# A change to a kernel

A Trainium2 kernel in raw Bass for eight cores. Each change is traced through the code before it is run; then its result is given, and at the end why.

## The inputs

From the reference program:

~~~python
D_MODEL = 2048
BATCH = 4
SEQ = 2048
DEPTH = 1
DEC_BATCH = 128
DEC_SEQ = 4
N_META = 16
CONV_W = 4
D_LRU = D_MODEL
LRU_HEADS = 16
LRU_HEAD_DIM = D_LRU // LRU_HEADS
LRU_C = 8.0
D_SSD = D_MODEL
SSD_HEAD_DIM = 64
SSD_HEADS = D_SSD // SSD_HEAD_DIM
SSD_GROUPS = 4
SSD_STATE = 128
SSD_CHUNK = 128
D_BC = SSD_GROUPS * SSD_STATE
D_CONV_SSD = D_SSD + 2 * D_BC
D_MIX = D_LRU + D_SSD
D_IN_PROJ = 2 * D_LRU + D_SSD + D_CONV_SSD + SSD_HEADS
D_FF = 4 * D_MODEL
EPS = 1e-6
def setup_inputs(seed: int = 0) -> dict:
    key = jax.random.key(seed)
    ks = jax.random.split(key, 32)
    f32 = jnp.float32
    def nrm(k, shape, scale):
        return jax.random.normal(k, shape, f32) * scale
    a0 = jax.random.uniform(ks[10], (DEPTH, D_LRU), f32, 0.9, 0.999)
    s = a0 ** (1.0 / LRU_C)
    lru_lambda = jnp.log(s) - jnp.log1p(-s)
    dt0 = jnp.exp(jax.random.uniform(ks[14], (DEPTH, SSD_HEADS), f32, np.log(1e-3), np.log(1e-1)))
    dt_bias = dt0 + jnp.log(-jnp.expm1(-dt0))
    return {
        "x_prompt": nrm(ks[0], (BATCH, SEQ, D_MODEL), 1.0),
        "x_sample": nrm(ks[1], (DEC_BATCH, DEC_SEQ, D_MODEL), 1.0),
        "state_lru_h": nrm(ks[2], (DEPTH, DEC_BATCH, D_LRU), 0.5),
        "state_lru_conv": nrm(ks[3], (DEPTH, DEC_BATCH, CONV_W - 1, D_LRU), 1.0),
        "state_ssd": nrm(ks[4], (DEPTH, DEC_BATCH, SSD_HEADS, SSD_HEAD_DIM, SSD_STATE), 0.1),
        "state_ssd_conv": nrm(ks[5], (DEPTH, DEC_BATCH, CONV_W - 1, D_CONV_SSD), 1.0),
        "meta_tokens": nrm(ks[6], (N_META, D_MODEL), 1.0),
        "g_mix": 1.0 + nrm(ks[7], (DEPTH, D_MODEL), 0.02),
        "w_in": nrm(ks[8], (DEPTH, D_MODEL, D_IN_PROJ), D_MODEL ** -0.5),
        "conv_lru_w": nrm(ks[9], (DEPTH, CONV_W, D_LRU), CONV_W ** -0.5),
        "conv_lru_b": nrm(ks[11], (DEPTH, D_LRU), 0.02),
        "lru_wa": nrm(ks[12], (DEPTH, LRU_HEADS, LRU_HEAD_DIM, LRU_HEAD_DIM), LRU_HEAD_DIM ** -0.5),
        "lru_ba": nrm(ks[13], (DEPTH, LRU_HEADS, LRU_HEAD_DIM), 0.02),
        "lru_wx": nrm(ks[15], (DEPTH, LRU_HEADS, LRU_HEAD_DIM, LRU_HEAD_DIM), LRU_HEAD_DIM ** -0.5),
        "lru_bx": nrm(ks[16], (DEPTH, LRU_HEADS, LRU_HEAD_DIM), 0.02),
        "lru_lambda": lru_lambda,
        "g_lru_out": 1.0 + nrm(ks[17], (DEPTH, D_LRU), 0.02),
        "conv_ssd_w": nrm(ks[18], (DEPTH, CONV_W, D_CONV_SSD), CONV_W ** -0.5),
        "conv_ssd_b": nrm(ks[19], (DEPTH, D_CONV_SSD), 0.02),
        "dt_bias": dt_bias,
        "a_log": jnp.log(jax.random.uniform(ks[20], (DEPTH, SSD_HEADS), f32, 1.0, 16.0)),
        "d_skip": 1.0 + nrm(ks[21], (DEPTH, SSD_HEADS), 0.1),
        "g_ssd_out": 1.0 + nrm(ks[22], (DEPTH, D_SSD), 0.02),
        "w_out": nrm(ks[23], (DEPTH, D_MIX, D_MODEL), D_MIX ** -0.5),
        "g_mlp": 1.0 + nrm(ks[24], (DEPTH, D_MODEL), 0.02),
        "w_up": nrm(ks[25], (DEPTH, D_MODEL, D_FF), D_MODEL ** -0.5),
        "w_down": nrm(ks[26], (DEPTH, D_FF, D_MODEL), D_FF ** -0.5),
        "g_final": 1.0 + nrm(ks[27], (D_MODEL,), 0.02),
    }
~~~

## The kernel

This version passes the check below. Parts that the changes do not touch are left out, as marked.

~~~python
import numpy as np
import concourse.bass as bass
import concourse.mybir as mybir
from concourse.bass_utils import run_bass_kernel_spmd
from contextlib import ExitStack
F32 = mybir.dt.float32
BF16 = mybir.dt.bfloat16
AF = mybir.ActivationFunctionType
ALU = mybir.AluOpType
MUL, ADD, SUB = ALU.mult, ALU.add, ALU.subtract
D = 2048
NPRE = 1040
# ... lines 13 to 16 left out
C_CSW, C_CSB, C_GSSD, C_DSK, C_DTB, C_ALOG, C_FLAG, C_GFIN, NCOLS = 176, 272, 296, 312, 328, 329, 330, 336, 352
PW, TW = 347, 364
PT = [(0, PW), (PW, PW), (2 * PW, NPRE - 2 * PW)]
MT = [(0, TW), (TW, TW), (2 * TW, TW)]
TT = [(0, TW), (TW, TW), (2 * TW, NU - 2 * TW)]
# ... lines 22 to 27 left out
def round_list(part):
    if part == 0:
        return [(k, 0, t) for k in "PM" for t in ("B", 0, 1)] + [("DP", 0, 0), ("DM", 0, 0)] + \
               [(k, 0, t) for t in (2, 3) for k in "PM"] + [("M", 0, "C")]
    z = [("Z", part - 1, j) for j in range(4)]
    if part < 4:
        return z + [(k, part, t) for t in ("B", 0, 1, 2, 3) for k in "PM"] + [("M", part, "C")]
# ... lines 35 to 37 left out
ROUNDS = [round_list(p) for p in range(6)]
JOBS = [[(key, ti) for key in r for ti in range(3)] for r in ROUNDS]
ORDER = [key for r in ROUNDS for key in r]
HEAD0 = 12
def slab_key(key):
    kind, g, t = key
    return ("x" if kind in "PM" else kind, g, t)
SLAB_ORDER, LAST_USE, CONV_AFTER, CONV_NO, P_NO, M_NO = [], {}, {}, {}, {}, {}
for _i, _key in enumerate(ORDER):
# ... lines 47 to 51 left out
    if _key[0] == "P":
        P_NO[_key] = len(P_NO)
    if _key[0] == "M":
        M_NO[_key] = len(M_NO)
# ... lines 56 to 64 stand in the diff
PRE_N = [None] + [[12 + (11 * c) // 3 for c in range(9)]] * 3 + [[12 + 9 * (c // 2) + 4 * (c % 2) for c in range(9)]]
POST_N = [None] + [[n + 2 for n in PRE_N[1]]] * 3 + [[n + 2 for n in PRE_N[4]]]
SEG_N = [None] + [[9] + [n + 1 for n in PRE_N[p][:-1]] for p in range(1, 5)]
EXP_N = [None] + [[n + (1 - n) % 3 for n in SEG_N[p]] for p in range(1, 5)]
# ... lines 69 to 77 left out
def w_tile(k):
    kind, g, t = SLAB_ORDER[k]
# ... lines 80 to 86 left out
    return {"B": 64 + g, "C": 68 + g}.get(t, 48 + 4 * g + (t if t in (0, 1, 2, 3) else 0))
def ssd_channel(g, t):
    return {"B": 16 + g, "C": 20 + g}.get(t, 4 * g + (t if t in (0, 1, 2, 3) else 0))
# ... lines 90 to 92 left out
    def ev(self, *name):
        self.n += self.step
        self.at[name] = self.n
        return self.handle, self.step
class Waits:
    def __init__(self, engine):
        self.engine, self.seen = engine, {}
    def wait_ge(self, sem, *name):
        if self.engine is None or sem is None:
            return
        value = sem.at[name]
        if self.seen.get(sem, 0) < value:
            self.seen[sem] = value
            self.engine.wait_ge(sem.handle, value)
# ... lines 107 to 120 left out
def build():
    nc = bass.Bass("TRN2", target_bir_lowering=False)
    def din(name, shape, dt=F32):
        return nc.dram_tensor(name, list(shape), dt, kind="ExternalInput").ap()
    def dout(name, shape, dt=F32):
        return nc.dram_tensor(name, list(shape), dt, kind="ExternalOutput").ap()
# ... lines 127 to 153 left out
    with ExitStack() as st:
        NAR = 106400
        arena_t = st.enter_context(nc.sbuf_tensor("arena", [128, NAR], BF16))
# ... lines 157 to 164 left out
        PE, AC, DV, PO = sem("pe_done"), sem("act_done"), sem("dve_done"), sem("pool_done")
# ... lines 166 to 185 left out
        def stage(pe, act, dve, pool, sp):
# ... lines 187 to 194 left out
            with nc.Block() as block:
                @block.tensor
                def _(e):
                    pe(e, Waits(e))
                @block.scalar
                def _(e):
                    act(e, Waits(e))
                @block.vector
                def _(e):
                    dve(e, Waits(e))
                @block.gpsimd
                def _(e):
                    pool(e, Waits(e))
                @block.sync
                def _(e):
                    sp(e, Waits(e))
        class Arena:
            def __init__(self):
                self.off = 0
            def alloc(self, shape, dt):
                n = int(np.prod(shape[1:]))
                nb = n * (2 if dt == F32 else 1)
                off = (self.off + 31) // 32 * 32
                assert off + nb <= NAR, ("arena overflow", off, nb)
                v = arena_t[:, off:off + nb]
                if dt == F32:
                    v = v.bitcast(F32)
                if shape[0] < 128:
                    v = v[0:shape[0]]
                if len(shape) == 3:
                    v = v.rearrange("p (a b) -> p a b", a=shape[1])
                elif len(shape) == 4:
                    v = v.rearrange("p (a b c) -> p a b c", a=shape[1], b=shape[2])
                self.off = off + nb
                return v
            def alloc2(self, shape, dt):
                return [self.alloc(shape, dt) for _ in range(2)]
        A = Arena()
        cols = A.alloc([128, NCOLS], F32)
# ... lines 234 to 249 left out
        PH_BASE = A.off
# ... lines 251 to 258 left out
        def const_pool(e, w):
# ... lines 260 to 262 left out
            for name, t_, n in (("idb", ident_b, 128), ("idf", ident_f, 32)):
                e.memset(t_, 1.0).then_inc(*PO.ev(name, 0))
                w.wait_ge(PO, name, 0)
                e.affine_select(out=t_, in_=t_, pattern=[[-1, n]], compare_op=ALU.is_equal, fill=0.0, base=0,
                                channel_multiplier=1).then_inc(*PO.ev(name, 1))
            e.memset(mask, 1.0).then_inc(*PO.ev("mk", 0))
            w.wait_ge(PO, "mk", 0)
            e.affine_select(out=mask, in_=mask, pattern=[[1, 128]], compare_op=ALU.is_ge, fill=0.0, base=0,
                            channel_multiplier=-1).then_inc(*PO.ev("mk", 1))
            e.memset(mask_s, 1.0).then_inc(*PO.ev("ms", 0))
            w.wait_ge(PO, "ms", 0)
            e.affine_select(out=ms3, in_=ms3, pattern=[[4, 16], [1, 4]], compare_op=ALU.is_ge, fill=0.0, base=0,
                            channel_multiplier=-1).then_inc(*PO.ev("ms", 1))
            w.wait_ge(PO, "ms", 1)
            e.affine_select(out=ms3, in_=ms3, pattern=[[-4, 16], [0, 4]], compare_op=ALU.is_ge, fill=0.0, base=0,
                            channel_multiplier=1).then_inc(*PO.ev("ms", 2))
            e.memset(seqmask, 1.0).then_inc(*PO.ev("sq", 0))
            w.wait_ge(PO, "sq", 0)
            e.affine_select(out=seqmask, in_=seqmask, pattern=[[-4, 16]], compare_op=ALU.is_ge, fill=0.0, base=0,
                            channel_multiplier=1).then_inc(*PO.ev("sq", 1))
            w.wait_ge(PO, "sq", 1)
            e.affine_select(out=seqmask, in_=seqmask, pattern=[[4, 16]], compare_op=ALU.is_ge, fill=0.0, base=3,
                            channel_multiplier=-1).then_inc(*PO.ev("sq", 2))
        def const_act(e, w):
            w.wait_ge(C_IN, "cols")
            e.activation(out=cneg, in_=cols[:, C_LAM:C_LAM + 16], func=AF.Exp, scale=-1.0).then_inc(*AC.ev("cn0"))
            e.activation(out=acol, in_=cols[0:32, C_ALOG:C_ALOG + 1], func=AF.Exp).then_inc(*AC.ev("ac0"))
            w.wait_ge(AC, "cn0")
            e.activation(out=cneg, in_=cneg, func=AF.Ln, bias=1.0, scale=1.0).then_inc(*AC.ev("cn1"))
# ... lines 292 to 301 left out
        A.off = PH_BASE
        wsl = [A.alloc([128, 16, 128], BF16) for _ in range(NSLAB)]
        YB = A.off
        ybuf = A.alloc([128, 16, NU], F32)
        MISC = A.off
        A.off = YB
        xnP = A.alloc([128, 16, NPRE], BF16)
        xnM = A.alloc([128, 16, NM], BF16)
        urP = A.alloc2([128, 1044], BF16)
# ... lines 311 to 316 left out
        MISC_END = A.off
        tailst = A.alloc2([128, 67], F32)
        LB = A.off
        xsP = A.alloc([128, 4, 3 * PW], BF16)
        BsP = A.alloc([128, 3 * PW], BF16)
# ... lines 322 to 327 stand in the diff
        xlm = A.alloc([128, NM], BF16)
        ram, iim, mm = (A.alloc([128, NM], F32) for _ in range(3))
        gl = A.alloc2([128, NU], BF16)
        gw = [A.alloc([128, 2, 128], BF16) for _ in range(3)]
        LRU_SMALL = A.off
        hsfin = A.alloc([128, 16, 16], F32)
# ... lines 334 to 340 stand in the diff
        rs = A.alloc2([128, TW], F32)
        dtw = A.alloc([128, 16, 32], BF16)
        A.off = XB
        dtT, dA, acum = (A.alloc([32, NPRE + NU], F32) for _ in range(3))
# ... lines 345 to 347 left out
        A.off = XB
# ... lines 349 to 358 left out
        uo = [A.alloc([128, 4, 128], BF16) for _ in range(NUO)]
# ... lines 360 to 364 left out
        CH_END = A.off
# ... lines 366 to 370 left out
        SAMPLES_END = A.off
        A.off = XB
        stb = [A.alloc([128, 16, 128], F32) for _ in range(3)]
        stT = [A.alloc([128, 2048], BF16) for _ in range(3)]
# ... lines 375 to 378 left out
        assert A.off <= CH_END, (A.off, CH_END)
        A.off = XB
        uS = A.alloc([128, 16, NU], BF16)
        US_END = A.off
        A.off = LB
        uL = A.alloc([128, 16, NU], BF16)
        assert A.off <= LRU_SMALL
        A.off = US_END
        assert US_END <= XB + 3 * 4096 + 3 * 2048
        usq_s = A.alloc([128, 16, 64], BF16)
        rstd_s = A.alloc([128, 4, 64], F32)
        S6 = A.off
        A.off = MISC
# ... lines 392 to 394 left out
        sqf = [A.alloc([128, HNU], F32) for _ in range(NSQ)]
        assert A.off <= MISC_END
        hpT, hbuf = uS, uL
        A.off = S6
        wsl += [A.alloc([128, 16, 128], BF16) for _ in range(NSLAB)]
# ... lines 400 to 402 left out
        sqb = [t[:, 0:HNU].bitcast(BF16) for t in yt6]
        def evac_engine(key):
            return DV if key[0] == "P" and key[1] < 4 else AC
        def bank3(b0, width):
# ... lines 407 to 412 stand in the diff
                return BsP if t == "B" else xsP[:, t, :]
            return Bs[g % 2] if t == "B" else Cs[g % 2] if t == "C" else xs[g % 2][:, t, :]
        def samples_of(u):
            return u[:, 1028:1140].rearrange("p (s j) -> p s j", j=7)
# ... lines 417 to 433 left out
        def pe_job(e, w, key, ti):
            kind = key[0]
            xn, tiles, shift = (xnP, PT, 0) if kind in ("P", "DP") else (xnM, MT, 0) if kind == "M" else (uS, TT, 0) if kind == "O" else (xnM, TT, 4)
# ... lines 437 to 449 left out
            else:
                w.wait_ge(DV, "xn", ti if xn is xnP else 3 + min(2, ti + (1 if shift else 0)))
            ps.wait_free(w, ti)
            ps.hold(ti, evac_engine(key), "ev", *key, 0 if ti < 2 else 1)
            for kc in range(16):
                i = e.matmul(out, lhsT=wt[:, kc, :], rhs=xn[:, kc, c0:c0 + n], start=kc == 0, stop=kc == 15)
            i.then_inc(*PE.ev("L", *key, ti))
        def pe_conv(e, w, key):
            kind, g, t = key
            d = dg[CONV_NO[key] % 2]
            w.wait_ge(PO, "dg", *key)
            w.wait_ge(evac_engine(key), "ev", *key, 1)
            for ti in range(3):
                ps.wait_free(w, 3 + ti)
                ps.hold(3 + ti, AC, "cv", *key)
                bk = ps_all[:, 3 + ti, :]
                if kind == "P":
                    c0, n = PT[ti]
                    u = urP[P_NO[key] % 2]
# ... lines 469 to 474 left out
                if kind == "M" and ti == 2:
                    w.wait_ge(PO, "ux", *key)
                    for k in range(4):
                        i = e.matmul(by_seq(bk[:, n:n + 64]), lhsT=d[:, k, :], rhs=samples_of(u)[:, :, k:k + 4], start=k == 0, stop=k == 3)
            i.then_inc(*PE.ev("cv", *key))
        def pe_gate(e, w, kind, h, which):
            tiles, xl = (PT, xlp) if kind == "P" else (TT, xlm)
            w.wait_ge(GW_IN[h % 3], "gw", h)
            w.wait_ge(AC, "cv", kind, 4, h)
            for ti, (c0, n) in enumerate(tiles):
# ... lines 485 to 488 left out
        def pe_dt_turns(e, w, step):
            if step == 0:
                w.wait_ge(DV, "wM")
                for b in (6, 7):
                    ps.wait_free(w, b)
                    ps.hold(b, DV, "tokm", b - 6)
                    for cc in range(4):
                        c0 = NPRE + 128 * (4 * (b - 6) + cc)
                        for x, src in enumerate((dtT, dA, acum)):
# ... lines 498 to 504 left out
            for c, (c0, q) in enumerate(PCH):
# ... lines 506 to 509 left out
        def pe_first_b(e, w, g):
            for b, cs in ((3, (1, 2, 3, 4)), (4, (5, 6, 7, 8)), (5, (0,))):
                ps.wait_free(w, b)
                ps.hold(b, AC, "bt9", g, b)
                w.wait_ge(AC, "cv", "P", g, "B")
# ... lines 515 to 518 left out
        def pe_first_x(e, w, g, c):
# ... lines 520 to 523 left out
            w.wait_ge(AC, "cv", "P", g, 3)
# ... lines 525 to 527 left out
        def pe_first_state(e, w, g, c):
# ... lines 529 to 535 left out
            e.matmul(ps_all[:, 5, :], lhsT=Bt9[0:q, c, :], rhs=xw[c % 2][0:q, :], start=c == 0, stop=c == 8).then_inc(*PE.ev("sup", g, c))
# ... lines 537 to 548 left out
        def pe_chunk_pre(e, w, g, c, before):
# ... lines 550 to 555 left out
            if c == 0:
                w.wait_ge(AC, "cv", "M", g, "C")
# ... lines 558 to 587 left out
        def pe_decode(e, w, m):
# ... lines 589 to 592 left out
            if x == 0:
                w.wait_ge(SX_IN[q % 3], "stT", q)
                w.wait_ge(PO, "st", 3)
                for ch in range(16):
                    i = e.matmul(ps_all[:, b, 4 * ch:4 * ch + 4], lhsT=stT[q % 3][:, 128 * ch:128 * ch + 128], rhs=Cs_s[:, ch // 4, 4 * q:4 * q + 4], start=True, stop=True)
            else:
                w.wait_ge(DV, "Bm", q)
                for j in range(4):
                    ch = 4 * (x - 1) + j
                    i = e.matmul(ps_all[:, b, 128 * j:128 * j + 128], lhsT=xw_s[:, 128 * ch:128 * ch + 128], rhs=Bm[q % 2][:, 128 * (x - 1):128 * x], start=True, stop=True)
            i.then_inc(*PE.ev("dec", m))
        def pe_samples_ssq(e, w):
# ... lines 605 to 607 left out
            for ch in range(16):
                i = e.matmul(ps_all[:, 6, 64 * (ch // 4):64 * (ch // 4) + 64], lhsT=ones_b, rhs=usq_s[:, ch, :], start=ch % 4 == 0, stop=ch % 4 == 3)
            i.then_inc(*PE.ev("ussq_s"))
        def pe_lru_ssq(e, w, h):
            w.wait_ge(AC, "sqb", h)
            for ti, (t0, nt) in enumerate(TT):
# ... lines 614 to 618 left out
        def mix_pe(e, w):
            for t in range(3):
                pe_sums(e, w, t, range(16))
            for p in range(6):
                for n, (key, ti) in enumerate(JOBS[p]):
                    pe_job(e, w, key, ti)
# ... lines 625 to 631 stand in the diff
                            pe_gate(e, w, "M", 15, n - 1)
                        if n - 2 in LSQ_N:
                            pe_lru_ssq(e, w, LSQ_N[n - 2])
                    if p in (0, 5):
# ... lines 636 to 639 left out
                    if n in POST_N[p]:
                        pe_chunk_post(e, w, p - 1, POST_N[p].index(n), SSQ_N[p].get(n - 2))
                    if n in PRE_N[p]:
                        pe_chunk_pre(e, w, p - 1, PRE_N[p].index(n), SSQ_N[p].get(n))
# ... lines 644 to 647 left out
                    if p == 4 and n >= HEAD0:
# ... lines 649 to 651 left out
                        if i == 3:
                            pe_conv(e, w, ("P", 4, h))
                        if i in (4, 5):
                            pe_gate(e, w, "P", h, i - 4)
# ... lines 656 to 668 left out
        def act_rstd(e, w, t):
# ... lines 670 to 672 left out
            if t >= 2:
                w.wait_ge(DV, "xn", t - 2)
            e.activation(out=r, in_=ps_all[:, 6 + t % 2, 0:n], func=AF.Ln, bias=epsc[:, 0:1], scale=1.0 / D).then_inc(*AC.ev("ln", t))
            w.wait_ge(AC, "ln", t)
            e.activation(out=r, in_=r, func=AF.Exp, scale=-0.5).then_inc(*AC.ev("rs", t))
        def act_evac(e, w, key, piece):
            kind, g, t = key
            w.wait_ge(PE, "L", *key, 1 + piece)
            if kind == "M":
                u, m = urM[M_NO[key] % 2], M_NO[key]
                if m >= 2:
                    w.wait_ge(PE, "cv", *M_ORDER[m - 2])
                if piece == 0:
                    i = e.copy(out=u[:, 0:2 * TW].rearrange("p (b t) -> p b t", b=2), in_=ps_all[:, 0:2, 0:TW])
                else:
                    e.copy(out=u[:, 2 * TW:1028], in_=ps_all[:, 2, 0:300])
                    e.copy(out=samples_of(u)[:, :, 3:7], in_=by_seq(ps_all[:, 2, 300:364]))
                    if m >= 2:
                        w.wait_ge(TL_OUT[m % 2], "tail", m - 2)
# ... lines 692 to 698 stand in the diff
                    i = e.copy(out=u[:, 3 + 2 * PW:3 + NPRE], in_=ps_all[:, 2, 0:NPRE - 2 * PW])
            elif kind == "O":
                if piece == 0:
                    i = e.copy(out=ybuf[:, t, 0:2 * TW].rearrange("p (b t) -> p b t", b=2), in_=ps_all[:, 0:2, 0:TW])
                else:
                    i = e.copy(out=ybuf[:, t, 2 * TW:NU], in_=ps_all[:, 2, 0:NU - 2 * TW])
            elif kind in "ZG":
                if kind == "Z":
                    dst, func = zs[:, t, :], AF.Silu
                    if g:
                        w.wait_ge(DV, "ya", g - 1, 8)
                        w.wait_ge(PO, "st", g - 1)
# ... lines 711 to 718 left out
            else:
                wd, c0, n = (PW, 0, NPRE) if kind == "DP" else (TW, NPRE, NU)
                w.wait_ge(DV, "xn", 5)
                bias = cols[0:32, C_DTB:C_DTB + 1]
                if piece == 0:
                    i = e.activation(out=dtT[:, c0:c0 + 2 * wd].rearrange("p (b t) -> p b t", b=2), in_=ps_all[0:32, 0:2, 0:wd], func=AF.Exp, bias=bias, scale=1.0)
# ... lines 725 to 730 stand in the diff
            wd = PW if kind == "P" else TW
            if g == 4:
                if kind == "P":
                    dst = xlp
                    if t:
                        w.wait_ge(DV, "q", "P", t - 1)
# ... lines 737 to 740 left out
                e.activation(out=thirds(dst, wd), in_=bank3(3, wd), func=AF.Identity, bias=cols[:, C_CLB + t:C_CLB + t + 1], scale=1.0).then_inc(*AC.ev("cv", *key))
                return
            ch = ssd_channel(g, t)
            if kind == "P" and g:
                w.wait_ge(PE, "sup", g - 1, 8)
            if kind == "M" and g >= 2:
                w.wait_ge(DV, "ya", g - 2, 8)
                w.wait_ge(PO, "st", g - 2)
            e.activation(out=thirds(dst_of(key), wd), in_=bank3(3, wd), func=AF.Silu, bias=cols[:, C_CSB + ch:C_CSB + ch + 1], scale=1.0).then_inc(*AC.ev("cv", *key))
        def act_dt_log(e, w):
            for k in ("DP", "DM"):
                w.wait_ge(AC, "ev", k, 0, 0, 1)
            e.activation(out=dtT, in_=dtT, func=AF.Ln, bias=1.0, scale=1.0).then_inc(*AC.ev("dtl"))
        def act_dt_decay(e, w):
            w.wait_ge(DV, "dbias")
            for c, (c0, q) in enumerate(PCH):
                i = e.activation(out=dA[:, c0:c0 + q], in_=acum[:, c0:c0 + q], func=AF.Exp, bias=dbias[:, c:c + 1], scale=-1.0)
            i.then_inc(*AC.ev("wP"))
            for c in range(8):
                c0 = NPRE + 128 * c
                i = e.activation(out=dA[:, c0:c0 + 128], in_=acum[:, c0:c0 + 128], func=AF.Exp, bias=acum[:, c0 + 127:c0 + 128], scale=-1.0)
            i.then_inc(*AC.ev("wM"))
            e.activation(out=decs, in_=acum[:, NPRE:NPRE + 1024].rearrange("p (c t) -> p c t", c=8)[:, :, 127], func=AF.Exp).then_inc(*AC.ev("decs"))
            c0 = NPRE + SQ0
# ... lines 765 to 800 left out
        def act_chunk_rstd(e, w, g, c):
            w.wait_ge(AC, "ssq", g, c)
            e.activation(out=ssq, in_=ssq, func=AF.Ln, bias=epsc[:, 0:1], scale=1.0 / 512).then_inc(*AC.ev("uln", g, c))
            w.wait_ge(AC, "uln", g, c)
            e.activation(out=ssq, in_=ssq, func=AF.Exp, scale=-0.5).then_inc(*AC.ev("urs", g, c))
# ... lines 806 to 808 left out
        def act_samples_rstd(e, w):
            w.wait_ge(PE, "ussq_s")
            e.activation(out=rstd_s, in_=ps_all[:, 6, 0:256].rearrange("p (g t) -> p g t", g=4), func=AF.Ln, bias=epsc[:, 0:1], scale=1.0 / 512).then_inc(*AC.ev("rs_s", 0))
            w.wait_ge(AC, "rs_s", 0)
            e.activation(out=rstd_s, in_=rstd_s, func=AF.Exp, scale=-0.5).then_inc(*AC.ev("rs_s", 1))
# ... lines 814 to 818 left out
        def act_lru_rstd(e, w):
            w.wait_ge(PE, "lssq", 15)
            e.activation(out=rstdL[:, 0:2 * TW].rearrange("p (b t) -> p b t", b=2), in_=ps_all[:, 3:5, 0:TW], func=AF.Ln, bias=epsc[:, 0:1], scale=1.0 / D)
            e.activation(out=rstdL[:, 2 * TW:NU], in_=ps_all[:, 5, 0:NU - 2 * TW], func=AF.Ln, bias=epsc[:, 0:1], scale=1.0 / D).then_inc(*AC.ev("lnL"))
            w.wait_ge(AC, "lnL")
            e.activation(out=rstdL, in_=rstdL, func=AF.Exp, scale=-0.5).then_inc(*AC.ev("rsL"))
# ... lines 825 to 845 left out
        def act_gate(e, w, kind, h, which):
            n, wd = (NPRE, PW) if kind == "P" else (NU, TW)
            dst = ((rap, iip) if kind == "P" else (ram, iim))[which]
            bias = (hba, hbx)[which][:, h:h + 1]
# ... lines 850 to 852 left out
            e.activation(out=thirds(dst, wd), in_=bank3(3, wd), func=AF.Tanh, bias=bias, scale=0.5).then_inc(*AC.ev("gate", kind, h, which))
        def act_decay(e, w, kind, h):
            r = rap[:, 0:NPRE] if kind == "P" else ram[:, 0:NU]
            w.wait_ge(AC, "gate", kind, h, 0)
            e.activation(out=r, in_=r, func=AF.Exp, bias=hc[:, h:h + 1], scale=hc[:, h:h + 1]).then_inc(*AC.ev("a", kind, h))
        def act_root(e, w, kind, h):
            m = mp[:, 0:NPRE] if kind == "P" else mm[:, 0:NU]
            w.wait_ge(DV, "aa", kind, h)
            e.activation(out=m, in_=m, func=AF.Sqrt, bias=1.0, scale=-1.0).then_inc(*AC.ev("root", kind, h))
        def mix_act(e, w):
# ... lines 863 to 866 left out
            for p in range(6):
                for n, (key, ti) in enumerate(JOBS[p]):
                    if evac_engine(key) is AC and ti:
# ... lines 870 to 882 left out
                        if n in LSQ_N:
                            act_lru_square(e, w, LSQ_N[n])
                        continue
                    if n in RSTD_N[p]:
# ... lines 887 to 893 stand in the diff
                            act_dt_log(e, w)
                        if key == ("M", 0, 3) and ti == 2:
                            act_dt_decay(e, w)
                        continue
                    act_first(e, w, p - 1, n)
                    if n in POST_N[p]:
                        act_chunk_post(e, w, p - 1, POST_N[p].index(n))
                    if n - 1 in POST_N[p][:8]:
                        act_chunk_square(e, w, p - 1, POST_N[p].index(n - 1))
                    if n in PRE_N[p]:
                        act_chunk_pre(e, w, p - 1, PRE_N[p].index(n), SSQ_N[p].get(n))
                    if p == 4 and n == LAST_SSQ_N:
                        act_chunk_ssq(e, w, 3, 7)
                    if p == 4 and n >= HEAD0:
# ... lines 908 to 910 left out
                        if i == 3:
                            act_conv(e, w, ("P", 4, h))
                        if i in (4, 5):
                            act_gate(e, w, "P", h, i - 4)
                        if i == 5:
                            if h:
                                act_decay(e, w, "M", h - 1)
                            act_decay(e, w, "P", h)
                        if i == 8:
# ... lines 920 to 922 left out
                            act_root(e, w, "P", h)
# ... lines 924 to 928 left out
        def dve_xn(e, w, t, kcs):
            c0, n = XT[t]
            dst = xnP if t < 3 else xnM
            for kc in kcs:
                w.wait_ge(AC, "rs", t)
                i = e.scalar_tensor_tensor(out=dst[:, kc, c0:c0 + n], in0=xst[t % 3][:, kc, 0:n], scalar=cols[:, C_GMIX + kc:C_GMIX + kc + 1], in1=rs[t % 2][:, 0:n], op0=MUL, op1=MUL)
                if kc == 15:
                    i.then_inc(*DV.ev("xn", t))
        def dve_evac(e, w, key, piece):
# ... lines 938 to 944 stand in the diff
                i = e.tensor_copy(out=u[:, 3 + 2 * PW:3 + NPRE], in_=ps_all[:, 2, 0:NPRE - 2 * PW])
            i.then_inc(*DV.ev("ev", *key, piece))
        def dve_dt(e, w):
            w.wait_ge(AC, "dtl")
            e.tensor_scalar(out=dA, in0=dtT, scalar1=acol[:, 0:1], scalar2=None, op0=MUL).then_inc(*DV.ev("dA"))
            w.wait_ge(DV, "dA")
            for c0, q in PCH + [(NPRE + 128 * c, 128) for c in range(8)]:
                i = e.tensor_tensor_scan(out=acum[:, c0:c0 + q], data0=ones_f[0:32, 0:q], data1=dA[:, c0:c0 + q], initial=0.0, op0=MUL, op1=ADD)
            c0 = NPRE + SQ0
            a3, d3 = by_seq(acum[:, c0:c0 + 64]), by_seq(dA[:, c0:c0 + 64])
            e.tensor_copy(out=a3[:, :, 0], in_=d3[:, :, 0]).then_inc(*DV.ev("sc", 0))
            for t in range(1, 4):
                w.wait_ge(DV, "sc", t - 1)
                e.tensor_tensor(out=a3[:, :, t], in0=a3[:, :, t - 1], in1=d3[:, :, t], op=ADD).then_inc(*DV.ev("sc", t))
            w.wait_ge(DV, "sc", 3)
            e.tensor_tensor(out=d3, in0=a3[:, :, 3:4].to_broadcast([32, 16, 4]), in1=a3, op=SUB).then_inc(*DV.ev("sd"))
            e.tensor_copy(out=dbias[:, 8:9], in_=acum[:, NPRE - 1:NPRE]).then_inc(*DV.ev("db", 8))
            for c in range(7, -1, -1):
# ... lines 963 to 965 left out
                if c:
                    i = e.tensor_tensor(out=dbias[:, c:c + 1], in0=dbias[:, c + 1:c + 2], in1=last, op=ADD)
                else:
                    i = e.scalar_tensor_tensor(out=dbias[:, 0:1], in0=dbias[:, 1:2], scalar=cols[0:32, C_FLAG:C_FLAG + 1], in1=last, op0=MUL, op1=ADD)
                i.then_inc(*(DV.ev("db", c) if c else DV.ev("dbias")))
        def dve_dt_weights(e, w):
            w.wait_ge(AC, "wP")
            e.tensor_tensor(out=dA[:, 0:16], in0=dA[:, 0:16], in1=dtT[:, 0:16], op=MUL)
            e.scalar_tensor_tensor(out=dA[:, 16:NPRE], in0=dA[:, 16:NPRE], scalar=cols[0:32, C_FLAG:C_FLAG + 1], in1=dtT[:, 16:NPRE], op0=MUL, op1=MUL).then_inc(*DV.ev("wP"))
            w.wait_ge(AC, "wM")
            e.tensor_tensor(out=dA[:, NPRE:NPRE + SQ0], in0=dA[:, NPRE:NPRE + SQ0], in1=dtT[:, NPRE:NPRE + SQ0], op=MUL).then_inc(*DV.ev("wM"))
            w.wait_ge(AC, "wS")
            e.tensor_tensor(out=dA[:, NPRE + SQ0:], in0=dA[:, NPRE + SQ0:], in1=dtT[:, NPRE + SQ0:], op=MUL).then_inc(*DV.ev("wS"))
# ... lines 979 to 990 left out
        def dve_first_x(e, w, g, c):
# ... lines 992 to 994 left out
            if c >= 2:
                w.wait_ge(PE, "sup", g, c - 2)
# ... lines 997 to 1004 left out
        def dve_first(e, w, g, n):
            for c in {4: (0, 1), 5: (2, 3), 6: (4, 5), 7: (6, 7), 8: (8,)}.get(n, ()):
                dve_first_x(e, w, g, c)
            if n == 9:
                w.wait_ge(PE, "sup", g, 8)
# ... lines 1010 to 1056 left out
        def dve_chunk_post(e, w, g, c):
# ... lines 1058 to 1060 left out
            if c < 8:
                w.wait_ge(PE, "su", g, c)
                w.wait_ge(DV, "hd", g, c)
                e.tensor_tensor(out=hT, in0=hT, in1=ps_all[:, 7, :], op=ADD).then_inc(*DV.ev("h", g, c))
# ... lines 1065 to 1098 left out
        def dve_decode(e, w, m):
# ... lines 1100 to 1113 left out
            for j in range(4):
                ch = 4 * (x - 1) + j
# ... lines 1116 to 1124 left out
        def dve_samples(e, w):
# ... lines 1126 to 1128 left out
            e.tensor_tensor(out=yo, in0=yo, in1=ysum, op=ADD).then_inc(*DV.ev("ys", 1))
            w.wait_ge(DV, "ys", 1)
            w.wait_ge(PO, "st", 3)
# ... lines 1132 to 1135 left out
        def dve_q(e, w, kind, h):
            x, r, i_, m = lru(kind)
            w.wait_ge(AC, "gate", kind, h, 1)
            e.scalar_tensor_tensor(out=i_, in0=i_, scalar=1.0, in1=x, op0=ADD, op1=MUL).then_inc(*DV.ev("q", kind, h))
# ... lines 1140 to 1153 left out
        def dve_scan(e, w, kind, h):
            x, r, i_, m = lru(kind)
            w.wait_ge(DV, "bt", kind, h)
            if kind == "P":
                e.tensor_tensor_scan(out=m, data0=r, data1=m, initial=0.0, op0=MUL, op1=ADD).then_inc(*DV.ev("scan", "P", h))
                w.wait_ge(DV, "scan", "P", h)
                e.tensor_tensor(out=tmpc[:, h:h + 1], in0=m[:, NPRE - 1:NPRE], in1=m[:, 15:16], op=SUB).then_inc(*DV.ev("hd", h))
                w.wait_ge(DV, "hd", h)
                e.scalar_tensor_tensor(out=h0col[:, h:h + 1], in0=tmpc[:, h:h + 1], scalar=fcol, in1=m[:, 15:16], op0=MUL, op1=ADD).then_inc(*DV.ev("hs", "P", h))
# ... lines 1163 to 1169 left out
            e.tensor_tensor(out=m0, in0=m0, in1=tmp16, op=ADD).then_inc(*DV.ev("s1", h))
            e.memset(r0, 0.0).then_inc(*DV.ev("s2", h))
            w.wait_ge(DV, "s2", h)
            w.wait_ge(DV, "hs", "P", h)
            e.tensor_tensor_scan(out=m, data0=r, data1=m, initial=h0col[:, h:h + 1], op0=MUL, op1=ADD).then_inc(*DV.ev("scan", "M", h))
# ... lines 1175 to 1181 left out
        def mix_dve(e, w):
            for t in range(2):
                e.memset(urP[t][:, 0:3], 0.0)
            for t in range(3):
                dve_xn(e, w, t, range(16))
            for p in range(5):
                for n, (key, ti) in enumerate(JOBS[p]):
                    if evac_engine(key) is DV and ti:
# ... lines 1190 to 1203 left out
                    if n in POST_N[p]:
                        dve_chunk_post(e, w, p - 1, POST_N[p].index(n))
                    if n in PRE_N[p]:
                        dve_chunk_pre(e, w, p - 1, PRE_N[p].index(n))
                    if n in RSTD_N[p]:
                        dve_chunk_norm(e, w, *RSTD_N[p][n])
                    if n in SEG_N[p]:
                        dve_seg(e, w, p - 1, SEG_N[p].index(n))
                    if p == 4 and n >= HEAD0:
# ... lines 1213 to 1224 left out
                        if i == 2 and h:
                            dve_bt(e, w, "P", h - 1)
                        if i == 3 and h:
                            dve_scan(e, w, "P", h - 1)
                            dve_q(e, w, "M", h - 1)
                        if i == 6:
                            dve_q(e, w, "P", h)
                            if h:
                                dve_aa(e, w, "M", h - 1)
                            dve_aa(e, w, "P", h)
# ... lines 1235 to 1237 left out
            dve_bt(e, w, "P", 15)
            dve_scan(e, w, "P", 15)
# ... lines 1240 to 1250 left out
            src = w_out[t, :, 2048:4096] if kind == "O" else w_in[w_tile(k)]
            e.dma_start(out=wsl[k % NSLAB], in_=src.rearrange("p (k n) -> p k n", k=16)).then_inc(*W_IN[k % NSLAB].ev("wi", k))
        def pool_diag(e, w, key):
# ... lines 1254 to 1264 stand in the diff
            if m >= 2:
                w.wait_ge(PE, "cv", *M_ORDER[m - 2])
            if g == 4:
                w.wait_ge(LC_IN, "lc")
                src = lcT[:, t, :]
            else:
                w.wait_ge(SC_IN, "sc")
                src = scT[:, ssd_channel(g, t), :]
            e.tensor_copy(out=samples_of(urM[m % 2])[:, :, 0:3], in_=src.rearrange("p (s j) -> p s j", j=3)).then_inc(*PO.ev("ux", *key))
        def pool_stash(e, w, g):
            w.wait_ge(AC, "ev", "Z", g, 3, 1)
            w.wait_ge(AC, "cv", "M", g, "C")
            e.tensor_copy(out=zs_s[:, 4 * g:4 * g + 4, :], in_=zs[:, :, SQ0:NU])
            e.tensor_copy(out=Cs_s[:, g, :], in_=Cs[g % 2][:, SQ0:NU]).then_inc(*PO.ev("st", g))
# ... lines 1279 to 1288 left out
        def chunks_done(w):
            w.wait_ge(DV, "ya", 3, 8)
            w.wait_ge(PO, "st", 3)
# ... lines 1292 to 1294 left out
        def mix_pool(e, w):
            e.dma_start(out=dtw, in_=w_dt.rearrange("p (k n) -> p k n", k=16)).then_inc(*DW_IN.ev("dtw"))
            for k in range(NSLAB):
                pool_slab(e, w, k)
# ... lines 1299 to 1311 stand in the diff
                        for h in range(3):
                            pool_gate_w(e, w, h)
                    if 1 <= p <= 4 and n == 12:
                        pool_stash(e, w, p - 1)
                    if p == 4 and n >= HEAD0:
                        h, i = (n - HEAD0) // 9, (n - HEAD0) % 9
                        if i == 0:
                            pool_diag(e, w, ("P", 4, h))
                        if i == 5:
                            pool_diag(e, w, ("M", 4, h))
# ... lines 1322 to 1329 left out
        def sp_x(e, w, t):
# ... lines 1331 to 1333 left out
            if t >= 3:
                w.wait_ge(DV, "xn", t - 3)
            for c in range(4):
                e.dma_start(out=xst[t % 3][:, 4 * c:4 * c + 4, 0:wd], in_=src[:, 4 * c * wd:(4 * c + 4) * wd].rearrange("p (k t) -> p k t", k=4)).then_inc(*X_IN[(t % 3) * 4 + c].ev("x", t, c))
        def sp_tail(e, w, key):
# ... lines 1339 to 1341 left out
            e.dma_start(out=o_tail[t if g == 4 else 16 + ssd_channel(g, t)], in_=tailst[m % 2]).then_inc(*TL_OUT[m % 2].ev("tail", m))
        def sp_dt(e, w):
            w.wait_ge(DV, "sd")
            e.dma_start(out=ac_dram, in_=acum[:, NPRE:NPRE + NU]).then_inc(*AC_OUT.ev("ac"))
# ... lines 1346 to 1380 left out
        def mix_sp(e, w):
            for t in range(6):
                sp_x(e, w, t)
            for p in range(5):
                for n, (key, ti) in enumerate(JOBS[p]):
# ... lines 1386 to 1399 left out
                    if n in EXP_N[p] and EXP_N[p].index(n) < 8:
                        sp_rb(e, w, p - 1, EXP_N[p].index(n) + 1)
# ... lines 1402 to 1528 left out
        def s6_act(e, w):
# ... lines 1530 to 1538 left out
            for f in range(16):
                w.wait_ge(DV, "ya", f)
                e.activation(out=hpT[:, f, :], in_=ybuf[:, f, :], func=AF.Identity, scale=cols[:, C_GMLP + f:C_GMLP + f + 1]).then_inc(*AC.ev("hp", f))
# ... lines 1542 to 1552 left out
            for f in range(16):
# ... lines 1554 to 1558 left out
                e.activation(out=ybuf[:, f, :], in_=ybuf[:, f, :], func=AF.Identity, scale=cols[:, C_GFIN + f:C_GFIN + f + 1]).then_inc(*AC.ev("yg", f))
# ... lines 1560 to 1564 left out
            e.activation(out=rl[0], in_=rl[0], func=AF.Exp, scale=-0.5).then_inc(*AC.ev("frstd"))
        def s6_dve(e, w):
            def add_squares(f, src, half, whole):
                if f == 0:
                    return
                for x in range(2):
# ... lines 1571 to 1577 left out
                    e.tensor_tensor(out=a, in0=a, in1=sqf[n % NSQ], op=ADD).then_inc(*DV.ev(half, f, x))
                DV.at[whole, f] = DV.at[half, f, 1]
            for f in range(16):
                w.wait_ge(Y_IN[f % 3], "xr", f)
                w.wait_ge(AC, "ev", "O", 5, f, 1)
                e.tensor_tensor(out=ybuf[:, f, :], in0=ybuf[:, f, :], in1=xrb[f % 3], op=ADD).then_inc(*DV.ev("xa", f))
# ... lines 1584 to 1591 left out
                e.tensor_tensor(out=ybuf[:, f, :], in0=ybuf[:, f, :], in1=yt6[f % 2], op=ADD).then_inc(*DV.ev("ya", f))
# ... lines 1593 to 1595 left out
            for c in range(4):
                for j in range(16):
# ... lines 1598 to 1600 left out
                    if c == 0 and j in (2, 3, 4):
                        t0, nt = TT[j - 2]
                        w.wait_ge(PE, "ms", j - 2)
                        e.tensor_scalar(out=rstd2[:, t0:t0 + nt], in0=ps_all[:, 6 + (j - 2) % 2, 0:nt], scalar1=1.0 / D, scalar2=EPS, op0=MUL, op1=ADD).then_inc(*DV.ev("ms", j - 2))
# ... lines 1605 to 1608 left out
                for f in range(16):
# ... lines 1610 to 1620 left out
                    e.tensor_tensor(out=ybuf[:, f, :], in0=ybuf[:, f, :], in1=yt6[n % 2], op=ADD).then_inc(*DV.ev("y", c, f))
# ... lines 1622 to 1677 left out
    cols = np.zeros((128, NCOLS), np.float32)
# ... lines 1679 to 1712 left out
        m.update(xp=by_tile(np.concatenate([xp, np.zeros((1, D), np.float32)], axis=0), PW), xm=by_tile(xm, TW),
                 cols=cc, xr=f(xm[4:].T).reshape(16, 128, NU), st_ssd=st, st_ssd_t=f(st.transpose(0, 2, 1)),
                 st_lru_h=by_chan(f(state_lru_h[0, 16 * c:16 * c + 16]), 16),
                 st_lru_conv=by_chan(f(state_lru_conv[0, 16 * c:16 * c + 16]), 16),
                 st_ssd_conv=by_chan(f(state_ssd_conv[0, 16 * c:16 * c + 16]), 24))
# ... lines 1718 to 1751 left out
~~~

## The check

Each version is built for the chip and then run in the instruction-level simulator with its race detector on. The run must end, and the outputs must be finite and agree with the reference within bounds. A version can fail by a data race, a semaphore race, a deadlock, NaN or inf, wrong values, a read of memory that it has not written, or a refusal by the build. The simulator fills memory that was never written with NaN and refuses most reads of bytes that still belong to an earlier tile. The race detector takes semaphore waits and drains, with what follows from them, as order. Queue order serves between TensorE's matmuls and transposes, except in the row-tile case below; on another engine it does not order a compute instruction's write after an earlier compute instruction's read, whatever the distance. It also counts as data races, when nothing orders them, two engines on one PSUM bank and 32-partition quadrant, reads included; two matmuls from different row tiles of one tiling mode into one bank and quadrant; and two Pool instructions in which different Q7 cores both read or both write the same 16 partitions, the cores being counted from each operand's start partition. A wait on an engine's compute instruction covers its earlier compute instructions. Most reads of SBUF or PSUM bytes last written under another tensor's name are refused, padding included.

## Change 1, to the kernel above

~~~diff
--- before.py
+++ after.py
@@ -56,9 +56,11 @@
     if _key[0] in "PM" and _key[1] < 4:
         CONV_AFTER[ORDER[_i + 1]] = _key
 CONVS = [CONV_AFTER[k] for k in ORDER if k in CONV_AFTER] + [(k, 4, h) for h in range(16) for k in "PM"]
-CONV_NO = {k: i for i, k in enumerate(CONVS)}
 P_ORDER, M_ORDER = list(P_NO), list(M_NO)
 SLAB_NO = {k: i for i, k in enumerate(SLAB_ORDER)}
+POOL_CONVS = [k for k in CONVS if k[0] == "P" and 1 <= k[1] < 4]
+PE_CONVS = [k for k in CONVS if k not in POOL_CONVS]
+CONV_NO = {k: i for i, k in enumerate(PE_CONVS)}
 LOAD_AFTER = {}
 for _k in range(NSLAB, len(SLAB_ORDER)):
     LOAD_AFTER.setdefault(LAST_USE[SLAB_ORDER[_k - NSLAB]], []).append(_k)
@@ -322,6 +324,8 @@
         Bt9 = A.alloc([128, 9, 128], BF16)
         xs, Bs, Cs = [A.alloc([128, 4, NM], BF16)], [A.alloc([128, NM], BF16)], [A.alloc([128, NM], BF16)]
         LB_END = A.off
+        pcv = [A.alloc([128, NPRE], F32) for _ in range(2)]
+        PCV_END = A.off
         A.off = LB
         xlp = A.alloc([128, 3 * PW], BF16)
         rap, iip, mp = (A.alloc([128, 3 * PW], F32) for _ in range(3))
@@ -334,7 +338,7 @@
         h0T = A.alloc([128, 16, 16], F32)
         tmp16 = A.alloc([128, 16], F32)
         lcT = A.alloc([128, 16, 48], BF16)
-        XB = max(A.off, LB_END)
+        XB = max(A.off, PCV_END)
         A.off = LB_END
         xst = [A.alloc([128, 16, TW], F32) for _ in range(3)]
         xsq = [A.alloc([128, TW], F32) for _ in range(4)]
@@ -407,6 +411,8 @@
             return ps_all[:, b0:b0 + 3, 0:width]
         def thirds(ap, width):
             return ap[:, 0:3 * width].rearrange("p (b t) -> p b t", b=3)
+        def on_pool(key):
+            return key[0] == "P" and 1 <= key[1] < 4
         def dst_of(key):
             kind, g, t = key
             if kind == "P":
@@ -625,7 +631,7 @@
                     if p == 0:
                         for t, kc in SQ_N.get(n, ()):
                             pe_sums(e, w, t, [kc])
-                    if ti == 2 and key in CONV_AFTER:
+                    if ti == 2 and key in CONV_AFTER and not on_pool(CONV_AFTER[key]):
                         pe_conv(e, w, CONV_AFTER[key])
                     if p == 5:
                         if n in (1, 2):
@@ -692,7 +698,7 @@
                     i = e.copy(out=tailst[m % 2], in_=ps_all[:, 2, 297:364])
             elif kind == "P":
                 u, m = urP[P_NO[key] % 2], P_NO[key]
-                w.wait_ge(PE, "cv", *P_ORDER[m - 2])
+                w.wait_ge(PO if on_pool(P_ORDER[m - 2]) else PE, "cv", *P_ORDER[m - 2])
                 if piece == 0:
                     i = e.copy(out=u[:, 3:3 + 2 * PW].rearrange("p (b t) -> p b t", b=2), in_=ps_all[:, 0:2, 0:PW])
                 else:
@@ -725,6 +731,12 @@
                 else:
                     i = e.activation(out=dtT[:, c0 + 2 * wd:c0 + n], in_=ps_all[0:32, 2, 0:n - 2 * wd], func=AF.Exp, bias=bias, scale=1.0)
             i.then_inc(*AC.ev("ev", *key, piece))
+        def act_pool_conv(e, w, key):
+            kind, g, t = key
+            ch = ssd_channel(g, t)
+            w.wait_ge(PO, "cv", *key)
+            w.wait_ge(PE, "sup", g - 1, 8)
+            e.activation(out=dst_of(key)[:, 0:NPRE], in_=pcv[0], func=AF.Silu, bias=cols[:, C_CSB + ch:C_CSB + ch + 1], scale=1.0).then_inc(*AC.ev("cv", *key))
         def act_conv(e, w, key):
             kind, g, t = key
             w.wait_ge(PE, "cv", *key)
@@ -887,7 +899,9 @@
                         act_chunk_rstd(e, w, *RSTD_N[p][n])
                     if p and n in EXP_N[p]:
                         act_chunk_exp(e, w, p - 1, EXP_N[p].index(n))
-                    if ti == 2 and key in CONV_AFTER:
+                    if ti == 2 and key in CONV_AFTER and not on_pool(CONV_AFTER[key]):
+                        if p and on_pool(ORDER[ORDER.index(CONV_AFTER[key]) - 1]):
+                            act_pool_conv(e, w, ORDER[ORDER.index(CONV_AFTER[key]) - 1])
                         act_conv(e, w, CONV_AFTER[key])
                     if p == 0:
                         if key == ("DM", 0, 0) and ti == 2:
@@ -938,7 +952,7 @@
             u, m = urP[P_NO[key] % 2], P_NO[key]
             w.wait_ge(PE, "L", *key, 1 + piece)
             if m >= 2:
-                w.wait_ge(PE, "cv", *P_ORDER[m - 2])
+                w.wait_ge(PO if on_pool(P_ORDER[m - 2]) else PE, "cv", *P_ORDER[m - 2])
             if piece == 0:
                 i = e.tensor_copy(out=u[:, 3:3 + 2 * PW].rearrange("p (b t) -> p b t", b=2), in_=ps_all[:, 0:2, 0:PW])
             else:
@@ -1254,11 +1268,27 @@
             kind, g, t = key
             c = CONV_NO[key]
             if c >= 2:
-                w.wait_ge(PE, "cv", *CONVS[c - 2])
+                w.wait_ge(PE, "cv", *PE_CONVS[c - 2])
             for k in range(4):
                 col = C_CLW + 16 * k + t if g == 4 else C_CSW + 24 * k + ssd_channel(g, t)
                 i = e.tensor_scalar(out=dg[c % 2][:, k, :], in0=ident_b, scalar1=cols[:, col:col + 1], scalar2=None, op0=MUL)
             i.then_inc(*PO.ev("dg", *key))
+        def pool_conv(e, w, key):
+            kind, g, t = key
+            c = POOL_CONVS.index(key)
+            u, out = urP[P_NO[key] % 2], pcv[0]
+            ch = ssd_channel(g, t)
+            w.wait_ge(DV, "xn", 5)
+            w.wait_ge(evac_engine(key), "ev", *key, 1)
+            if c:
+                w.wait_ge(AC, "cv", *POOL_CONVS[c - 1])
+            tap = lambda k: cols[:, C_CSW + 24 * k + ch:C_CSW + 24 * k + ch + 1]
+            e.tensor_scalar(out=out, in0=u[:, 0:NPRE], scalar1=tap(0), scalar2=None, op0=MUL).then_inc(*PO.ev("tap", 0, *key))
+            for k in range(1, 4):
+                w.wait_ge(PO, "tap", k - 1, *key)
+                e.tensor_scalar(out=pcv[1], in0=u[:, k:k + NPRE], scalar1=tap(k), scalar2=None, op0=MUL).then_inc(*PO.ev("prod", k, *key))
+                w.wait_ge(PO, "prod", k, *key)
+                e.tensor_tensor(out=out, in0=out, in1=pcv[1], op=ADD).then_inc(*(PO.ev("tap", k, *key) if k < 3 else PO.ev("cv", *key)))
         def pool_ext(e, w, key):
             kind, g, t = key
             m = M_NO[key]
@@ -1299,13 +1329,17 @@
             e.dma_start(out=scT, in_=st_sc).then_inc(*SC_IN.ev("sc"))
             for p in range(6):
                 for n, (key, ti) in enumerate(JOBS[p]):
-                    if ti == 0 and key in CONV_AFTER:
+                    if ti == 0 and key in CONV_AFTER and CONV_AFTER[key][1] == 0:
                         pool_diag(e, w, CONV_AFTER[key])
+                    if ti == 0 and (on_pool(key) or key[0] == "M" and 1 <= key[1] < 4 and key[2] == "C"):
+                        pool_diag(e, w, ("M",) + key[1:])
                     if ti == 0 and key[0] == "M":
                         pool_ext(e, w, key)
                     if ti == 2:
                         for k in LOAD_AFTER.get(key, ()):
                             pool_slab(e, w, k)
+                    if ti == 2 and on_pool(key):
+                        pool_conv(e, w, key)
                     if p == 1 and n == 15:
                         w.wait_ge(DV, "xn", 5)
                         e.dma_start(out=lcT, in_=st_lc).then_inc(*LC_IN.ev("lc"))
~~~

### Trace

1. Hunks in order.
 - Conv numbering: `CONV_NO` now counts `PE_CONVS` only; `POOL_CONVS` holds P convs of groups 1 to 3.
 - Allocation: `pcv`, two fp32 [128, 1040] tiles after `LB_END`; `XB` uses `PCV_END`.
 - `on_pool`: a predicate.
 - `mix_pe`: skips `pe_conv` for pool keys, so banks 3 to 5 lose those uses.
 - `act_evac`, `dve_evac`: the wait before reusing `urP` becomes PO for pool keys.
 - `act_pool_conv`: Silu from `pcv[0]` into `xsP`/`BsP`, AC event `cv`.
 - `mix_act`: the new call just before the matching M conv.
 - `pool_diag`: waits on `PE_CONVS[c - 2]`.
 - `pool_conv`: seven Pool instructions, PO events `tap`, `prod`, `cv`.
 - `mix_pool`: diag schedule changed, `pool_conv` added at ti 2.

2. Space, in bf16 elements from the first aligned offset after `LB` (allocations align to 32; NM = 1092 from `MT`, NU = 1088 from the M halo of 4). `xsP` 0-4164, `BsP` 4192-5233, `Bt9` 5248-6400, `xs` 6400-10768, `Bs` 10784-11876, `Cs` 11904-12996. So `pcv[0]` is 13024-15104 and `pcv[1]` 15104-17184. The LRU layout over the same base: `xlp` 0-1041, `rap` 1056-3138, `iip` 3168-5250, `mp` 5280-7362, `xlm` 7392-8484, `ram` 8512-10696, `iim` 10720-12904, `mm` 12928-15112, `gl` 15136-16224 and 16224-17312, `gw` 17312-18080, then `hsfin`, `h0T`, `tmp16`, `lcT` up to 19904. Since 19904 exceeds 17184, `XB` does not move. There is no growth and no overflow.

3. Which live data shares `pcv`? `xst[0]` begins at the same 13024. Its readers feed `xn`, and `pool_conv` opens with `w.wait_ge(DV, "xn", 5)`, which covers xn 0 and xn 3; each xn waited on `rs`, behind the sums. `gw` and `lcT` are loaded at p = 1, n = 15, while pcv is in use, but begin at 17312 and 19136, past 17184. `mm` and `gl` are group 4 buffers. `gl` overlaps `pcv[1]`, last touched by Pool in conv (P,3,3); ACT has waited for that conv's PO `cv` in `act_pool_conv` at (M,3,C), before any G evacuation of round 4. `mm` overlaps `pcv[0]`, last read by ACT; the DVE work on the M head follows waits on AC `gate` and `a`, later AC events. Thus a write-after-read by ACT itself does not arise: its own read is of `pcv[0]`, its own `gl` write lies elsewhere.

4. The seven Pool instructions. Tap 0 writes `pcv[0]`; k = 1 waits for `tap 0`, writes `pcv[1]`, waits for `prod 1`, adds in place; k = 2 waits for `tap 1` before it overwrites `pcv[1]`; k = 3 ends in `cv`. Can the next conv's tap 0 overwrite `pcv[0]` under ACT's read? `w.wait_ge(AC, "cv", *POOL_CONVS[c - 1])` stands first. Its prod 1 on `pcv[1]` comes after that wait too, and AC `cv` followed PO `cv`. The Pool rule of the Trainium skill, that consecutive instructions are not a barrier between Q7 cores, is met: each dependence has a semaphore wait, and all operands start at partition 0. All are in SBUF, so Pool's ban on PSUM is respected; pointer scalars [128,1] fp32 are already used by `pool_diag` on Pool.

5. Bounds and values. The widest read is `u[:, 3:1043]` of 1044; columns 0-2 are zeroed by DVE before its evacuations, 3-1042 written by `dve_evac`, both covered by the wait on `ev ..., 1`. Column `C_CSW + 24*k + ch` equals that of `pool_diag`. fp32 taps are no less exact than bf16 diagonals. Bias and Silu match `act_conv`. Only 1040 of 1041 destination columns are written; PCH chunks lie within NPRE as printed for `acum` and `dbias`, and the spare column still holds group 0's value.

6. Reuse of `urP`. In round 1, (P,1,B) and (P,1,0) follow (P,0,2) and (P,0,3), PE convs, so PE is waited. (P,1,1) waits PO `cv` (P,1,B). In round 4, (P,4,0) and (P,4,1) are evacuated by ACT and wait PO for (P,3,2) and (P,3,3); (P,4,2) returns to PE. Every reader of a slot is therefore waited for.

7. Is each pool conv served on ACT? Round p runs Z0..Z3, PB, MB, P0, M0 ... P3, M3, MC. At (P,1,0) ti 2 the conv is (M,1,B), whose predecessor in `ORDER` is (P,1,B), so its activation is issued. At MC ti 2 it is (M,g,3), giving (P,g,3). At the next Z0 it is MC, predecessor (M,g,3), nothing added. All five per group occur once. Writing `xsP` waits `sup, g - 1, 8`, which DVE expects by n = 9, before n = 17.

8. Diag order. Group 0 gives 11 PE convs, index 0-10. Then (M,1,B) is 11, issued at PB ti 0, waiting for `cv` of (M,0,3). (M,1,0) is 12, waits (M,0,C), issued by PE at (Z,0,0). MC is 16, at its own key, waits (M,1,2), issued by PE at (P,1,3). (M,0,C) itself is caught by `CONV_AFTER[key][1] == 0` at Z0. Sequence and `dg` parity agree with PE. Group 4 pairs continue from there.

9. Could Pool's blocking close a cycle? `pool_conv` (P,1,0) sits at ti 2 of its key and needs AC `cv` (P,1,B), issued by ACT at (P,1,0) ti 2. That needs PO `cv` (P,1,B), earlier in Pool's queue, and `sup`. The M conv behind it needs `dg` (M,1,B) and `ux` (M,1,B), both issued by Pool earlier. Slab loads due at a key precede its `pool_conv`. DVE's evac of (P,1,2) needs PO `cv` (P,1,0), two keys back. For group 2, (P,2,B) needs AC `cv` (P,1,3), issued at MC of round 1. All edges point backwards in key order.

10. PSUM. `ps.hold` is left out for `ps` itself, but `pe_conv` calls `wait_free` and `hold` itself in PE order, so dropping P convs drops both writer and reader. `pe_first_b` waits AC `cv` P g B and `pe_first_x` waits P g 3; both names are still emitted, by `act_pool_conv`.

11. Weighing. No fault is found. The riskiest new access is Pool's write of `pcv`, laid over `xst[0]` and later `mm` and `gl`; `w.wait_ge(DV, "xn", 5)` closes the front and ACT's wait on PO `cv` the back. A residual risk lies in left-out lines that might name PE `cv` of a pool key. The forecast is a pass.

Verdict before the run: it passes the check (chance of passing: 84 in 100).

### Result

The version passed the check. It also gave the right result on a Trainium2 chip.

## Why change 1 passed

A near version failed with a data race:

~~~text
RaceCondition: Single-core race (core 0)
WRITE(arena) without proper synchronization with prior op READ(arena) which is Pool instruction #97, but this WRITE is only synchronized with Pool instructions through #96. The current op is SDMA packets on SWDGE queue 0 (qPoolDynamic) engines 0,1,2,3,4,5,6,7,8,9,10,11,12,13,14,15 (#15 on engine 0).
Prior Instruction I-22633 :  PL TensorTensor out=[dt.float32@arena_set+32400:[[53200, 128], [1, 1040]]] in=[dt.float32@arena_set+32400:[[53200, 128], [1, 1040]], dt.float32@arena_set+34480:[[53200, 128], [1, 1040]]] op=AluOpType.add  update:S[pool_done]++1
[cut]
~~~

From that version to this one (the hunks that bear on the fault; one other is left out):

~~~diff
--- before.py
+++ after.py
@@ -325,5 +325,5 @@
         xs, Bs, Cs = [A.alloc([128, 4, NM], BF16)], [A.alloc([128, NM], BF16)], [A.alloc([128, NM], BF16)]
         LB_END = A.off
-        pcv = [A.alloc([128, NPRE], F32) for _ in range(3)]
+        pcv = [A.alloc([128, NPRE], F32) for _ in range(2)]
         PCV_END = A.off
         A.off = LB
@@ -1277,17 +1277,17 @@
             kind, g, t = key
             c = POOL_CONVS.index(key)
-            u, out = urP[P_NO[key] % 2], pcv[c % 2][:, 0:NPRE]
+            u, out = urP[P_NO[key] % 2], pcv[0]
             ch = ssd_channel(g, t)
             w.wait_ge(DV, "xn", 5)
             w.wait_ge(evac_engine(key), "ev", *key, 1)
-            if c >= 2:
-                w.wait_ge(AC, "cv", *POOL_CONVS[c - 2])
+            if c:
+                w.wait_ge(AC, "cv", *POOL_CONVS[c - 1])
             tap = lambda k: cols[:, C_CSW + 24 * k + ch:C_CSW + 24 * k + ch + 1]
             e.tensor_scalar(out=out, in0=u[:, 0:NPRE], scalar1=tap(0), scalar2=None, op0=MUL).then_inc(*PO.ev("tap", 0, *key))
             for k in range(1, 4):
                 w.wait_ge(PO, "tap", k - 1, *key)
-                e.tensor_scalar(out=pcv[2], in0=u[:, k:k + NPRE], scalar1=tap(k), scalar2=None, op0=MUL).then_inc(*PO.ev("prod", k, *key))
+                e.tensor_scalar(out=pcv[1], in0=u[:, k:k + NPRE], scalar1=tap(k), scalar2=None, op0=MUL).then_inc(*PO.ev("prod", k, *key))
                 w.wait_ge(PO, "prod", k, *key)
-                e.tensor_tensor(out=out, in0=out, in1=pcv[2], op=ADD).then_inc(*(PO.ev("tap", k, *key) if k < 3 else PO.ev("cv", *key)))
+                e.tensor_tensor(out=out, in0=out, in1=pcv[1], op=ADD).then_inc(*(PO.ev("tap", k, *key) if k < 3 else PO.ev("cv", *key)))
         def pool_ext(e, w, key):
             kind, g, t = key
~~~

The easiest place to break was the right edge of `pcv`. It is laid over group 4's buffers, and `gw` and `lcT` are loaded by Pool DMA from `if p == 1 and n == 15:`, one job after `pool_conv` of `("P", 1, "B")` at n = 14. In 2-byte elements from the first aligned offset after `LB`, two tiles occupy 13024 to 17184; `gw` starts at 17312 and `lcT` at 19136. `for _ in range(2)` keeps both clear.

The near version's third tile, `pcv[2]`, spans 17184 to 19264, across all of `gw` and the first 128 elements of `lcT`. The message fits: the add's out is at 32400 (64800 in 2-byte elements, so the first aligned offset after `LB` is 51776), and its second input at 34480 is 2080 fp32 further, which is `pcv[2]`. The out being `pcv[0]` and the timing point, likely, to the last add of `("P", 1, "B")`, Pool #97; the DMA was ordered only through #96. Whether it is the `lcT` or a `gw` load is cut off.

The deciding rule comes from the message and the check: off TensorE, a queued write is not ordered after an earlier compute instruction's read without a wait or an explicit drain. This version orders `pcv[0]` reuse by `w.wait_ge(AC, "cv", *POOL_CONVS[c - 1])`, with `pcv[1]` as the product.

The trace in hindsight. Step 3 decided it: `gw` and `lcT` "begin at 17312 and 19136, past 17184", and the recount agrees. False details:

Step 3: "a write-after-read by ACT itself does not arise". `act_root` writes `mm` in place, and `mm` (12928 to 15112) covers `pcv[0]`; `w.wait_ge(DV, "aa", kind, h)` stands before that write.

Step 7: "before n = 17", if that is taken as the time of the first write. The first `act_pool_conv` is at `("P", 1, 0)`, ti 2, n = 20.

Step 9: "two keys back". `("P", 1, 0)` is four keys before `("P", 1, 2)`; two only among P keys. "All edges point backwards in key order" is too strong as well: the wait of `pool_conv` for `("P", 1, 0)` on AC `cv` of `("P", 1, "B")` stays within one key, as the step itself says. No cycle closes there, since the Pool event behind it is earlier in Pool's queue.

None changes the outcome. The pass settles step 11's doubt about unseen waits naming PE `cv`. Steps 6, 8 and 10 lean on left-out lines for round 4 and the `ps` helper.

To carry over. When scratch tiles are laid over buffers of a later phase, add up their end against each overlaid buffer that a DMA fills early, and look for a wait on the last scratch read before that DMA.
